# A change to a kernel

A Trainium2 kernel in Tile. Each change is traced through the code before it is run; then its result is given, and at the end why.

## The inputs

From the reference program:

~~~python
D_MODEL = 2048
BATCH = 1
SEQ = 256
DEPTH = 1
N_META = 16
BLOCK = 128
PAD = BLOCK - N_META
EPS = 1e-6
MASK_VALUE = -1e30
FOX_HEADS = 8
FOX_HEAD_DIM = D_MODEL // 16
FOX_WIDTH = FOX_HEADS * FOX_HEAD_DIM
GLA_HEADS = 4
GLA_KEY_WIDTH = D_MODEL // 2
GLA_VAL_WIDTH = D_MODEL
GLA_DK = GLA_KEY_WIDTH // GLA_HEADS
GLA_DV = GLA_VAL_WIDTH // GLA_HEADS
GLA_RANK = 16
GLA_TAU = 16.0
GLA_CHUNK = 64
D_FF = 4 * D_MODEL
SPLITS = (FOX_WIDTH, FOX_WIDTH, FOX_WIDTH, FOX_HEADS,
          GLA_KEY_WIDTH, GLA_KEY_WIDTH, GLA_VAL_WIDTH, GLA_VAL_WIDTH, GLA_RANK,
          D_MODEL, D_MODEL)
D_IN_PROJ = 3 * FOX_WIDTH + FOX_HEADS + 2 * GLA_KEY_WIDTH + 2 * GLA_VAL_WIDTH + GLA_RANK + 2 * D_MODEL
kernel_name = "fox_gla_gated_hybrid_block"
_drawn_inputs = setup_inputs
def setup_inputs(seed: int = 0) -> dict:
    key = jax.random.key(seed)
    ks = jax.random.split(key, 16)
    nrm = lambda k, shape, fan_in: jax.random.normal(k, shape, jnp.float32) * (fan_in ** -0.5)
    gain = lambda k, shape: 1.0 + 0.02 * jax.random.normal(k, shape, jnp.float32)
    return {
        "x": jax.random.normal(ks[0], (BATCH, SEQ, D_MODEL), jnp.float32),
        "meta_tokens": jax.random.normal(ks[1], (N_META, D_MODEL), jnp.float32),
        "norm_mix_g": gain(ks[2], (DEPTH, D_MODEL)),
        "w_in": nrm(ks[3], (DEPTH, D_MODEL, D_IN_PROJ), D_MODEL),
        "b_forget": jax.random.uniform(ks[4], (DEPTH, FOX_HEADS), jnp.float32, 1.0, 5.0),
        "w_alpha2": nrm(ks[5], (DEPTH, GLA_RANK, GLA_KEY_WIDTH), GLA_RANK),
        "b_alpha": 0.01 * jax.random.normal(ks[6], (DEPTH, GLA_KEY_WIDTH), jnp.float32),
        "gla_norm_g": gain(ks[7], (DEPTH, GLA_VAL_WIDTH)),
        "w_o_fox": nrm(ks[8], (DEPTH, FOX_WIDTH, D_MODEL), FOX_WIDTH),
        "w_o_gla": nrm(ks[9], (DEPTH, GLA_VAL_WIDTH, D_MODEL), GLA_VAL_WIDTH),
        "w_out": nrm(ks[10], (DEPTH, D_MODEL, D_MODEL), D_MODEL),
        "norm_mlp_g": gain(ks[11], (DEPTH, D_MODEL)),
        "w_ff1": nrm(ks[12], (DEPTH, D_MODEL, D_FF), D_MODEL),
        "w_ff2": nrm(ks[13], (DEPTH, D_FF, D_MODEL), D_FF),
        "final_norm_g": gain(ks[14], (D_MODEL,)),
    }
def setup_inputs(seed=0):
    import zlib
    import numpy as np
    out = dict(_drawn_inputs(seed))
    spreads = {}
    factors = {'norm_mix_g': 3.667,
     'b_alpha': 8.0,
     'gla_norm_g': 8.0,
     'norm_mlp_g': 11.643,
     'final_norm_g': 7.759}
    for name, (base, spread) in spreads.items():
        noise = np.random.default_rng([zlib.crc32(name.encode()), seed]).standard_normal(out[name].shape)
        drawn = base * np.exp(spread * noise) if base else spread * noise
        out[name] = __import__('jax').numpy.asarray(drawn.astype(out[name].dtype))
    for name, factor in factors.items():
        out[name] = (out[name] * factor).astype(out[name].dtype)
    return out
~~~

## The kernel

This version passes the check below. Parts that the changes do not touch are left out, as marked.

~~~python
from contextlib import ExitStack, nullcontext
import concourse.bass as bass
import concourse.tile as tile
from concourse import mybir
from concourse._compat import with_exitstack
F32 = mybir.dt.float32
F32R = mybir.dt.float32r
BF16 = mybir.dt.bfloat16
I32 = mybir.dt.int32
AF = mybir.ActivationFunctionType
ALU = mybir.AluOpType
AX = mybir.AxisListType
PSUM = bass.MemoryType.PSUM
P = 128
D = 2048
KT = D // P
NM = 16
NT = 256
NA = NM + NT
EPS = 1e-6
FOX_H, FOX_D = 8, 128
GLA_H, GLA_DK, GLA_DV = 4, 256, 512
C = 64
K0 = NM + C
D_FF = 8192
NG = 4
MASKED = -1e30
BIG = 3.0e38
# ... lines 29 to 34 stand in the diff
O_GA, O_GF, O_GG = 9224, 9240, 11288
def stream():
    s = []
    for h in range(GLA_H):
        gates = [("in", O_GR + 512 * h + 128 * i, 0) for i in range(4)]
        keys = [("in", O_GK + 256 * h + 128 * i, 0) for i in range(2)]
        queries = [("in", O_GQ + 256 * h + 128 * i, 0) for i in range(2)]
        s += gates + queries + keys if h == 0 else keys + queries
        s += [("in", O_GV + 512 * h + 128 * i, 0) for i in range(4)]
        if h > 0:
            s += gates
    for h in range(FOX_H):
# ... lines 47 to 55 stand in the diff
        s += [("fox", 128 * j, 0)]
        s += [("gla", 128 * j, 0), ("gla", 128 * (j + 1), 0)]
    s += [("out", 128 * j, 0) for j in range(KT)]
    for g in range(NG):
        s += [("ff1", 2048 * g + 128 * j, 0) for j in range(KT)]
# ... lines 61 to 63 left out
def trunk(ctx: ExitStack, tc: tile.TileContext, hT, w_small, w_all, consts, w_alpha2, out):
    nc = tc.nc
    serial = [0]
    def nm(s):
        serial[0] += 1
        return f"{s}_{serial[0]}"
    const = ctx.enter_context(tc.tile_pool(name="const", bufs=1))
    keep = ctx.enter_context(tc.tile_pool(name="keep", bufs=1))
    wp = ctx.enter_context(tc.tile_pool(name="wp", bufs=5))
    tmp = ctx.enter_context(tc.tile_pool(name="tmp", bufs=2))
    dram = ctx.enter_context(tc.tile_pool(name="dram", bufs=1, space=bass.MemoryType.DRAM))
    pg = ctx.enter_context(tc.tile_pool(name="pg", bufs=3, space=PSUM))
    px = ctx.enter_context(tc.tile_pool(name="px", bufs=5, space=PSUM))
    cum = ExitStack()
    lin = cum.enter_context(tc.tile_pool(name="lin", bufs=1))
    def bank(pool, s):
        return pool.tile([P, 512], F32, tag="bank", name=nm(s))
    waiting = []
    def later(n, fn):
        waiting.append([n, fn])
    def issued():
        for e in list(waiting):
            e[0] -= 1
            if e[0] <= 0:
                waiting.remove(e)
                e[1]()
# ... lines 90 to 92 left out
    chunk = [0]
    HK = KT // 2
    def pair(meta=False, low=False):
        n = HK * P
        w = wp.tile([P, 2 * n + 64], F32R, tag="w", name=nm("w"))
        a, b = (0, 20) if meta else (56, 56) if low else (24, 24)
        return [w[:, at : at + n].rearrange("p (k m) -> p k m", m=P) for at in (a, n + b)]
    def weight_half(c, i, hi=None, meta=False, low=False):
        raw = wp.tile([P, HK * P], F32, tag="raw", name=nm("raw"), bufs=RAW)
        upper, lo = pair(meta, low)
        if hi is None:
            hi = upper
        def step(k0, n):
            k = slice(k0, k0 + n)
            cols = slice(k0 * P, (k0 + n) * P)
            nc.sync.dma_start(raw[:, cols], w_all[c][:, i * HK * P + cols.start : i * HK * P + cols.stop])
            r = raw.rearrange("p (k m) -> p k m", m=P)[:, k, :]
            copied = nc.scalar.copy(hi[:, k, :], r).ins
            nc.vector.tensor_tensor(lo[:, k, :], r, hi[:, k, :].bitcast(F32), op=ALU.subtract)
            return copied
        return hi, lo, step
    def next_weights(keep_hi=None, meta=False, low=False):
# ... lines 115 to 117 left out
        for i in range(2):
            hi, lo, step = weight_half(c, i, None if keep_hi is None else keep_hi[:, HK * i : HK * (i + 1), :], meta, low)
            copied = step(0, HK)
# ... lines 121 to 123 left out
    behind = []
    def made(copied, units=2):
        for e in list(behind):
            e[0] -= units
            if e[0] <= 0:
                behind.remove(e)
                with tc.issue_after(copied):
                    e[1]()
    def wide_weights(c0, q, low=False, pairs=False):
        k0 = 4 * q
        parts = []
        for i in range(2):
            raw = wp.tile([P, HK * P], F32, tag="raw", name=nm("raw"), bufs=RAW)
            hi, lo = (t.rearrange("p k m -> p (k m)").rearrange("p (k c m) -> p k c m", k=2, m=P) for t in pair(low=low))
            r = raw.rearrange("p (c k m) -> p c k m", k=2, m=P)
            cols = slice((k0 + 2 * i) * P, (k0 + 2 * i + 2) * P)
# ... lines 140 to 146 left out
            copied = nc.scalar.copy(hi, r).ins
# ... lines 148 to 151 left out
    def steps(ap):
        return ap.rearrange("p (i a e) -> p a i e", a=4, e=4)
# ... lines 154 to 156 left out
        nc.tensor.matmul(steps(ps), hi, steps(row(x)), start=first, stop=False)
# ... lines 158 to 165 left out
    def gemm2(w, x, k0=0, nk=KT, pool=None, last=None):
        ps = bank(pool or pg, "ps")
        for k in range(nk):
            hi, lo = w(k0 + k)
            if last is None or k < nk - 1:
                mac2(ps, hi, lo, x[:, k], k == 0, k == nk - 1)
            else:
                nc.tensor.matmul(steps(ps), hi, steps(row(x[:, k])), start=False, stop=False)
                nc.tensor.matmul(steps(ps[:, 0:NT]), lo, steps(last), start=False, stop=True)
        issued()
        return ps
    def token_rows(x, n, between=None, nk=KT, **kw):
        pts = [[bank(px, "pt") for _ in range(2)] for _ in range(n)]
        for i, q in [(i, q) for i in range(n) for q in range(nk // 4 - 1)] + [(i, nk // 4 - 1) for i in range(n)]:
            w = wide_weights(chunk[0] + 4 * i, q, **kw)
            for k in range(4 * q, 4 * q + 4):
                hi, lo = w(k)
                for t, ps in enumerate(pts[i]):
                    xh, xl = (x[:, k, o, P * t : P * t + P] for o in range(2))
                    nc.tensor.matmul(steps(ps), xh, steps(hi), start=(k == 0), stop=False)
                    nc.tensor.matmul(steps(ps), xh, steps(lo), start=False, stop=False)
                    nc.tensor.matmul(steps(ps), xl, steps(hi), start=False, stop=(k == nk - 1))
                if between and k == 9:
                    between()
        chunk[0] += 4 * n * nk // KT
        issued()
# ... lines 192 to 204 stand in the diff
                                    both[32 * c : 32 * c + 32, 0:n].rearrange("s (i e) -> s i e", i=4))
# ... lines 206 to 213 stand in the diff
                      for o in range(2))
            split_to(hi, lo, back[:, :, t])
    def gemm_all(w):
        ps = bank(pg, "psa")
        for k in range(KT):
# ... lines 219 to 221 left out
        issued()
        return ps
    def join(ps):
        b = tmp.tile([P, NM], F32, tag="join", name=nm("join"))
        nc.scalar.copy(b, ps[:, NA : NA + NM])
        nc.vector.tensor_tensor(ps[:, 0:NM], ps[:, 0:NM], b, op=ALU.add)
    def total(ps, t=None):
        b = tmp.tile([P, NT], F32, tag="evb", name=nm("evb"), bufs=1)
        nc.scalar.copy(b, ps[:, NT:512])
        if t is None:
            t = tmp.tile([P, NT], F32, tag="evt", name=nm("evt"), bufs=4)
        nc.vector.tensor_tensor(t, ps[:, 0:NT], b, op=ALU.add)
        return t
    def split_to(dst_hi, dst_lo, src):
        nc.scalar.copy(dst_hi, src)
        nc.vector.tensor_tensor(dst_lo, src, dst_hi.bitcast(F32), op=ALU.subtract)
    def split(pool, tag, src, bufs=None):
        kw = {} if bufs is None else {"bufs": bufs}
        hi = pool.tile(list(src.shape), F32R, tag=tag + "h", name=nm(tag + "h"), **kw)
        lo = pool.tile(list(src.shape), F32R, tag=tag + "l", name=nm(tag + "l"), **kw)
# ... lines 242 to 251 left out
    def halves(n):
        return [scratch[0].tile([P, NA], F32R, tag=t, name=nm(t), bufs=1)[:, 0:n] for t in ("csh", "csl")]
    def root_of_sums(y, ps, part, v, scale):
        hi, lo = halves(y.shape[-1])
        split_to(hi, lo, part)
# ... lines 257 to 259 left out
    def root(y, ps, v, r, scale):
        nc.vector.tensor_scalar(v, ps, scale, EPS, op0=ALU.mult, op1=ALU.add)
        nc.vector.tensor_scalar(r.bitcast(I32), v.bitcast(I32), 1, None, op0=ALU.logical_shift_right)
        nc.vector.tensor_scalar(y.bitcast(I32), r.bitcast(I32), -1.0, 1597463007.0, op0=ALU.mult, op1=ALU.add)
        for _ in range(3):
            nc.vector.tensor_tensor(r, y, y, op=ALU.mult)
            nc.vector.scalar_tensor_tensor(r, r, -0.5, v, op0=ALU.mult, op1=ALU.mult)
            nc.vector.scalar_tensor_tensor(y, r, 1.5, y, op0=ALU.add, op1=ALU.mult)
# ... lines 268 to 274 stand in the diff
    x_hi, x_lo = x_row[:, :, 0:NA], x_row[:, :, NA:]
    x = x_row[:, :, NM : NM + 2 * NT].rearrange("p k (o t) -> p k o t", t=NT)
    X_LO = slice(NM, NM + NA)
    cons = const.tile([P, 425], F32, name="cons")
    ident, scan = cons[:, 0:P], cons[:, P : P + NA]
    ggn, ba, bf = cons[:, 400:416], cons[:, 416:424], cons[:, 424:425]
    room = keep.tile([P, KT * 2 * NT + 64], F32, tag="s2", name="room")
    at_room = [0]
    def take(*shape):
        n = 1
        for d in shape:
            n *= d
        ap = room[:, at_room[0] : at_room[0] + n]
        at_room[0] += n
        if len(shape) == 2:
            ap = ap.rearrange("p (a b) -> p a b", b=shape[1])
# ... lines 291 to 298 stand in the diff
    sqs = [take(4, NA) for _ in range(2)]
    acc = take(4, NA)
    meta = take(KT, NM)
    def first_weights(c0, n, k0):
        raw = wp.tile([P, HK * P], F32, tag="raw", name=nm("raw"), bufs=RAW)
        hi, lo = pair()
        r, hi, lo = (t[:, 0 : 2 * n * P].rearrange("p (c k m) -> p c k m", k=2, m=P)
                     for t in (raw, hi.rearrange("p k m -> p (k m)"), lo.rearrange("p k m -> p (k m)")))
        def load(c, m):
            return nc.sync.dma_start(r[:, c : c + m], w_all[c0 + c : c0 + c + m, :, k0 * P : (k0 + 2) * P].rearrange(
                "c p (k m) -> p c k m", m=P))
        def cut(c, m, ks=slice(0, 2)):
            cs = slice(c, c + m)
            i = nc.scalar.copy(hi[:, cs, ks], r[:, cs, ks])
            nc.vector.tensor_tensor(lo[:, cs, ks], r[:, cs, ks], hi[:, cs, ks].bitcast(F32), op=ALU.subtract)
            return i.ins
        return hi, lo, load, cut
    def load_h(eng, k0, n):
        eng.dma_start(h[:, k0 : k0 + n, :], hT[:, k0 : k0 + n, :])
    def square(q):
        sq = acc if q == 0 else sqs[q % 2]
        nc.scalar.activation(sq, h[:, 4 * q : 4 * q + 4, 0:NA], AF.Square)
        if q:
            nc.vector.tensor_tensor(acc, acc, sq, op=ALU.add)
    stages = {}
    def load_stage(s, part):
        c0, n = ((0, 4), (4, 3))[part]
# ... lines 326 to 333 left out
    for cols in (NT, NT, NT, NT):
# ... lines 335 to 339 left out
    for s in range(KT // 2):
# ... lines 341 to 345 left out
        for kk in range(2):
# ... lines 347 to 355 left out
            elif kk == 0:
                for w, n in ((wa, 4), (wb, 3)):
                    copied = w[3](0, n)
        if s == 0:
            wa[3](2, 2)
            for kk in range(2):
                copied = wb[3](0, 3, slice(kk, kk + 1))
        at = [(w[0][:, c], w[1][:, c]) for w, n in ((wa, 4), (wb, 3)) for c in range(n)]
# ... lines 364 to 372 left out
        if s < KT // 2 - 1:
            groups = [range(4), range(4, NF)] if s else [range(2), range(2, 4), range(4, NF)]
            order = [(c, 2 * s + kk, part) for g in groups for kk in range(2) for part in range(2) for c in g]
        else:
            order = [(c, 2 * s + kk, part) for c in range(NF) for kk in range(2) for part in range(2)]
# ... lines 378 to 382 left out
    chunk[0] = NF
# ... lines 384 to 405 left out
    both = take(NA)
# ... lines 407 to 436 left out
        nc.vector.tensor_tensor(four, four, half.unsqueeze(3).to_broadcast([P, 2, 4, C]), op=ALU.subtract)
# ... lines 438 to 460 left out
    def gla_gates(ts):
        sg = att.tile([P, 4, NT], F32, tag="sg", name=nm("sg"))
# ... lines 463 to 468 left out
    def padded(pool, name, cols, dtype=F32):
# ... lines 470 to 473 left out
    NB = NA - 4 * C
# ... lines 475 to 479 left out
    own = lin.tile([C, 4, NB], F32, name="own")
    nc.gpsimd.memset(own, 1.0)
    nc.gpsimd.affine_select(own, own, pattern=[[-NB, 4], [0, NB]], compare_op=ALU.is_ge, fill=0.0, base=0,
                            channel_multiplier=1)
    nc.gpsimd.affine_select(own, own, pattern=[[NB, 4], [1, NB]], compare_op=ALU.is_ge, fill=0.0, base=0,
                            channel_multiplier=-1)
    def gla_head(hd, sg, ready=None):
# ... lines 487 to 543 left out
        def turn(i, vT):
            if not pv:
                pv.extend(bank(px, s) for s in ("p0", "p1"))
            cols = slice(P * i, P * (i + 1))
            nc.tensor.transpose(pv[0][:, cols], vT[:, 0:P], ident)
            nc.tensor.transpose(pv[1][:, cols], vT[:, P : 2 * P], ident)
            if i == 3:
                p2 = bank(px, "p2")[:, 0:P]
                nc.tensor.transpose(p2, vg, ident)
                split_to(*v0, pv[0])
                nc.scalar.copy(v1, pv[1])
                nc.scalar.copy(vz, p2)
# ... lines 556 to 587 left out
        def sums():
# ... lines 589 to 594 left out
                nc.vector.tensor_tensor(oT[:, i, :], oT[:, i, :], st["sg"][:, i, :], op=ALU.mult)
# ... lines 596 to 598 left out
        if sg is None:
            sg = gla_gates(None)
# ... lines 601 to 605 left out
    att = cum.enter_context(tc.tile_pool(name="att", bufs=1, reuse_waits="tile"))
# ... lines 607 to 611 left out
    ps = bank(pg, "psa")
# ... lines 613 to 638 left out
    og = og_tile()
    cum.close()
    branches = ExitStack()
    late = branches.enter_context(tc.tile_pool(name="late", bufs=1, reuse_waits="tile"))
    of = operand(late, "of", FOX_H, at=24)
    fox = ExitStack()
    att = fox.enter_context(tc.tile_pool(name="fox", bufs=2, reuse_waits="tile"))
# ... lines 646 to 657 left out
    def fox_head(hd):
        fk = att.tile([P, NA], F32, tag="fk", name=nm("fk"))
        fq = att.tile([P, NT], F32, tag="fq", name=nm("fq"))
        ps = gemm_all(next_weights(meta=True))
# ... lines 662 to 669 left out
        for dst, src in ((nc0[:, NM:], negc[:, hd, NM : NM + P]), (negc[:, hd, NM + P :],) * 2):
# ... lines 671 to 690 left out
        ps = gemm_all(next_weights(meta=True))
# ... lines 692 to 709 left out
        def turn_p():
            pt = bank(px, "pt")
# ... lines 712 to 719 left out
        def out_v():
# ... lines 721 to 723 left out
            nc.scalar.copy(of[:, hd, 0, :], po[:, 0:NT])
            nc.vector.tensor_tensor(of[:, hd, 1, :], po[:, 0:NT], of[:, hd, 0, :].bitcast(F32),
                                    op=ALU.subtract)
            nc.scalar.copy(og4[:, four], corners(po[:, 0:NT]))
        def out_corners():
            pu = bank(px, "pu")
# ... lines 730 to 732 left out
            nc.scalar.copy(vz, pu[:, 0:P])
            nc.vector.tensor_tensor(pz.rearrange("p (b q) -> p b q", q=NM), same,
                                    pu[:, 2 * P - NM : 2 * P].unsqueeze(1).to_broadcast([P, NC, NM]), op=ALU.mult)
            later(1, lambda: fill_corners(pu, vz, pz))
        def fill_corners(pu, vz, pz):
            nc.tensor.matmul(pu[:, 2 * P : 3 * P], vz, pz, start=True, stop=True)
            nc.vector.tensor_tensor(og4, og4, pu[:, 2 * P : 3 * P].rearrange("p (h c q) -> p h c q", c=2, q=NM),
                                    op=ALU.add)
            hi, lo = (of[:, hd - 3 : hd + 1, o, :].rearrange("p h (c q) -> p h c q", q=P)[:, :, :, P - NM :]
                      for o in range(2))
            split_to(hi, lo, og4)
        later(2, turn_v)
        later(2, turn_p)
        later(3, out_v)
        if four == 3:
# ... lines 748 to 753 stand in the diff
        s = late.tile([P, NT], F32, tag="gate", name=nm("gate"), bufs=5)
        nc.scalar.activation(s, t, AF.Sigmoid)
# ... lines 756 to 807 stand in the diff
            nc.scalar.activation(acc, ht[:, j, :], AF.Square)
        else:
            sq = gat.tile([P, NT], F32, tag="hsq", name=nm("hsq"))
            nc.scalar.activation(sq, ht[:, j, :], AF.Square)
            nc.gpsimd.tensor_tensor(acc, acc, sq, op=ALU.add)
    def add_residual(j, ps):
        b = tmp.tile([P, NT], F32, tag="evb", name=nm("evb"), bufs=1)
        nc.scalar.copy(b, ps[:, NT:512])
        nc.vector.tensor_tensor(ht[:, j, :], ps[:, 0:NT], ht[:, j, :], op=ALU.add)
        nc.vector.tensor_tensor(ht[:, j, :], ht[:, j, :], b, op=ALU.add)
    fast = ExitStack()
# ... lines 819 to 927 stand in the diff
            a_box[g] = operand(keep, "a", at=48, tag="s1")
        return a_box[g]
# ... lines 930 to 940 stand in the diff
    for j in range(KT):
        add_residual(j, gemm2(next_weights(), y))
        nc.scalar.activation(x2[:, j, 0, :], ht[:, j, :], AF.Identity, scale=gain(1, j))
        nc.vector.scalar_tensor_tensor(x2[:, j, 1, :], ht[:, j, :], gain(1, j),
                                       x2[:, j, 0, :].bitcast(F32), op0=ALU.mult, op1=ALU.subtract)
        square_sum(j, acc2)
        if j < 4:
            nc.vector.tensor_scalar(gained[:, NT * j : NT * (j + 1)], ht[:, j, :], gain(1, j), None, op0=ALU.mult)
        if j == 3:
# ... lines 950 to 958 stand in the diff
                    run()
# ... lines 960 to 966 stand in the diff
    parts = ones_tile[:, PARTS_AT : PARTS_AT + 2 * NT]
    unit = ones_tile[:, PARTS_AT + 1024 + 16 : PARTS_AT + 1024 + 16 + 2 * NT]
    nc.gpsimd.memset(unit.bitcast(F32), 1.0)
    def norm2():
        hi, lo = parts[:, 0:NT], parts[:, NT:]
        split_to(hi, lo, acc2)
        v = gat.tile([P, 2], F32, name="r2v", bufs=1)
        ps = bank(px, "pn")
        for t in range(2):
            for n, part in enumerate((hi, lo)):
                nc.tensor.matmul(steps(ps[:, NT * t : NT * t + NT]), part[:, P * t : P * t + P], steps(unit[:, 0:NT]),
                                 start=(t == 0 and n == 0), stop=(t == 1 and n == 1), skip_group_check=True)
        nc.vector.tensor_copy(v, ps[:, 0 : 2 * NT : NT])
# ... lines 980 to 987 stand in the diff
        s = gat.tile([P, NT], F32, tag="hsq", name=nm("asq"))
        nc.vector.tensor_tensor(s, t, t, op=ALU.mult)
        split_to(a[:, f, 0, :], a[:, f, 1, :], s)
    def hidden(a, b, pt, slots, summed=False):
        both = turn_tile()
        u = both[:, 4 * NT :].rearrange("p (t f) -> p t f", t=2)
        def part(t):
            nc.scalar.activation(u[:, t, :], pt[t], AF.Relu, scale=r2[:, t : t + 1])
            nc.scalar.activation(u[:, t, :], u[:, t, :], AF.Square)
            return cells(u[:, t, :])
        def ready(back):
            turned_parts(a, b, back)
            if summed:
                token_sums(s_a, lambda i, t: back[:, 2 * i : 2 * i + 2, t], both[:, 0 : 8 * P])
        turn([lambda t=t: part(t) for t in range(2)], ready, both, slots=slots)
    def gathered(g, b, pt):
        js = slice(4 * b, 4 * b + 4)
        rs = [ht[:, js, P * t : P * t + P] for t in range(2)]
        for r, ps in zip(rs, pt):
            if g == 0:
                nc.scalar.copy(r, cells(ps))
            else:
                nc.vector.tensor_tensor(r, cells(ps), r, op=ALU.add)
        if g < NG - 2:
            return
        def add(back):
            for t in range(2):
                r = ht[:, js, P * t : P * t + P].rearrange("p j (c r) -> p j c r", r=32)
                nc.gpsimd.tensor_tensor(r, r, back[:, :, t], op=ALU.add)
        def reload():
            nc.scalar.dma_start(ht[:, js, :], kept[:, 4 * b * NT : 4 * (b + 1) * NT].rearrange("p (j t) -> p j t", t=NT))
        turn([lambda r=r: r for r in rs], add, turn_tile(), slots=(8, 11, 14), reload=reload)
    def normed(j):
        square_sum(j, acc)
        nc.scalar.activation(ht[:, j, :], ht[:, j, :], AF.Identity, scale=gain(2, j))
        if j == 0:
            tc.keep_in_program_order(nc.scalar.preload_act_table_set("natural_log_exp_and_others"))
    acc = gat.tile([P, NT], F32, tag="acc", name="acc3", bufs=1)
    index = 0
# ... lines 1027 to 1033 stand in the diff
            run()
            if index == 0 and i == 2:
                norm2()
            if i in at and steps_next:
                steps_next[at.index(i)]()
        if index == 1:
            spread()
# ... lines 1041 to 1046 stand in the diff
    for f in range(12, KT):
        relu2(a, f, gemm2(next_weights(low=True), x2))
    for j in range(KT - NL):
        add_residual(j, gemm2(next_weights(low=True), a))
        normed(j)
    whi = keep.tile([P, 8 + NL * KT * P + 56], F32R, tag="s2", name="whi_last")[:, 40 : 40 + NL * KT * P].rearrange(
        "p (n k m) -> p n k m", k=KT, m=P)
    ends = []
    def lower(n):
        j, ps = KT - NL + n, bank(pg if n < 2 else px, "ps")
        w = next_weights(whi[:, n], low=True)
        for k in range(KT):
            nc.tensor.matmul(steps(ps[:, 0:NT]), w(k)[1], steps(a[:, k, 0, :]), start=(k == 0), stop=(k == KT - 1))
        ends.append((j, w, ps))
    def half(t0, between, within=None):
        tok = slice(t0, t0 + P)
# ... lines 1063 to 1091 left out
    def row(i, sqs):
        tok = slice(P * i, P * (i + 1))
        sums = pn[i][:, 0:P]
# ... lines 1095 to 1098 left out
        nc.scalar.activation(y, sums, AF.Ln, scale=1.0 / D, bias=eps)
# ... lines 1100 to 1137 left out
def kernel(**inputs):
# ... lines 1139 to 1151 left out
    blocks = stream()
    w_all = np.empty((len(blocks), P, D), f32)
    for i, (name, c, r) in enumerate(blocks):
        m = mats[name]
        dst = w_all[i].reshape(P, KT, P)
# ... lines 1157 to 1164 left out
    hT = np.concatenate([a["meta_tokens"], a["x"][0]], axis=0).T
    gains = np.stack([a["norm_mix_g"][0], a["norm_mlp_g"][0], a["final_norm_g"]], axis=1)
# ... lines 1167 to 1189 left out
~~~

## The check

Each version is built for the chip and then run in the instruction-level simulator with its race detector on. The run must end, and the outputs must be finite and agree with the reference within bounds. A version can fail by a data race, a semaphore race, a deadlock, NaN or inf, wrong values, a read of memory that it has not written, or a refusal by the build. The simulator fills memory that was never written with NaN and refuses most reads of bytes that still belong to an earlier tile. Tile gives a tile its slot at its first write; tiles of one tag take their slots in the order in which the code first writes them, while other ready work may be reordered; a deadlock over slots is found when the kernel is built. The race detector takes semaphore waits and drains, with what follows from them, as order. Queue order serves between TensorE's matmuls and transposes, except in the row-tile case below; on another engine it does not order a compute instruction's write after an earlier compute instruction's read, whatever the distance. It also counts as data races, when nothing orders them, two engines on one PSUM bank and 32-partition quadrant, reads included; two matmuls from different row tiles of one tiling mode into one bank and quadrant; and two Pool instructions in which different Q7 cores both read or both write the same 16 partitions, the cores being counted from each operand's start partition. A wait on an engine's compute instruction covers its earlier compute instructions. Most reads of SBUF or PSUM bytes last written under another tensor's name are refused, padding included.

## Change 1, to the kernel above

~~~diff
--- before.py
+++ after.py
@@ -29,6 +29,7 @@
 RAW = 5
 NL = 4
 SUMS_AT = 32
+SX_AT = 0
 PARTS_AT = 56
 O_FQ, O_FK, O_FV, O_FF = 0, 1024, 2048, 3072
 O_GQ, O_GK, O_GV, O_GR = 3080, 4104, 5128, 7176
@@ -47,9 +48,9 @@
         s += [("in", o + 128 * h, 0) for o in (O_FK, O_FQ, O_FV)]
     s += [("in", o + 128 * j, 0) for j in (12, 13, 14) for o in (O_GF, O_GG)][0:5]
     for b in range(3):
-        s += [("in", o + 128 * j, 0) for o in (O_GF, O_GG) for j in range(4 * b, 4 * b + 4)]
+        s += [("gla", 128 * j, 0) for j in range(4 * b, 4 * b + 4)]
+        s += [("in", o + 128 * j, 0) for o in (O_GG, O_GF) for j in range(4 * b, 4 * b + 4)]
         s += [("fox", 128 * j, 0) for j in range(4 * b, 4 * b + 4, 2)]
-        s += [("gla", 128 * j, 0) for j in range(4 * b, 4 * b + 4)]
     for j in (12, 14):
         if j == 14:
             s += [("in", o, 0) for o in (O_GG + 128 * 14, O_GF + 128 * 15, O_GG + 128 * 15)]
@@ -192,13 +193,12 @@
         return pts
     def cells(ap):
         return ap.rearrange("p (j m) -> p j m", m=P)
-    def turn(rows, then, both, into=None, slots=(10, 12, 14), reload=None):
+    def turn(rows, then, both, far=None, slots=(10, 12, 14), reload=None):
         n = 4 * NT
         for t, r in enumerate(rows):
             nc.vector.transpose(both[:, 0:n].rearrange("p (i t j r) -> p t i j r", i=4, t=2, r=32)[:, t],
                                 r().rearrange("p j (i s) -> p i j s", i=4, s=32))
-        back = both[:, n:] if into is None else into
-        there = dram.tile([P, n], F32, tag="there", name=nm("there"), bufs=2)
+        there = far or dram.tile([P, n], F32, tag="there", name=nm("there"), bufs=2)
         def away():
             for c in range(4):
                 nc.scalar.dma_start(there.rearrange("(i s) (c e) -> c s i e", i=4, c=4)[c],
@@ -206,8 +206,12 @@
         behind.append([slots[0], away])
         if reload:
             behind.append([slots[0], reload])
-        behind.append([slots[1], lambda: nc.scalar.dma_start(back, there)])
-        behind.append([slots[2], lambda: then(back.rearrange("p (c t j r) -> p j t c r", c=4, t=2, r=32))])
+        if far is None:
+            back = both[:, n:]
+            behind.append([slots[1], lambda: nc.scalar.dma_start(back, there)])
+            behind.append([slots[2], lambda: then(returned(back))])
+    def returned(back):
+        return back.rearrange("p (c t j r) -> p j t c r", c=4, t=2, r=32)
     def turned_parts(dst, b, back):
         for t in range(2):
             hi, lo = (dst[:, 4 * b : 4 * b + 4, o, P * t : P * t + P].rearrange("p j (c r) -> p j c r", r=32)
@@ -268,7 +272,7 @@
     def operand(pool, name, nk=KT, at=0, **kw):
         t = pool.tile([P, at + nk * 2 * NT], F32R, name=nm(name), **kw)
         return t[:, at:].rearrange("p (k o t) -> p k o t", o=2, t=NT)
-    h = keep.tile([P, KT, NA + 3], F32, name="h")
+    h = keep.tile([P, KT, NA + 3], F32, tag="h", name="h")
     ROW = 576
     x_row = keep.tile([P, 0 + KT * ROW + 24], F32R, tag="s1", name="x")[:, 0 : 0 + KT * ROW].rearrange(
         "p (k r) -> p k r", r=ROW)[:, :, 0 : 2 * NA]
@@ -291,8 +295,9 @@
         return ap
     wsm = take(KT, 40)
     wa2 = take(1024)
+    residual = [h]
     def gain(i, k):
-        return h[:, k, NA + i : NA + i + 1]
+        return residual[0][:, k, NA + i : NA + i + 1]
     NF = 7
     warm = bank(px, "warm")
     first_ps = [bank(pg if c < 3 else px, "ps") for c in range(NF)]
@@ -748,6 +753,15 @@
             later(3, out_corners)
     for hd in range(FOX_H):
         fox_head(hd)
+    def token_sums(dst, src, temp):
+        v = temp.rearrange("p (s k m) -> p s k m", s=4, m=P)
+        c, d = (v[:, i].rearrange("p k (c r) -> p k c r", r=32) for i in (0, 1))
+        s3, s4 = (v[:, i].rearrange("p k (c r) -> p k c r", r=32) for i in (2, 3))
+        nc.vector.tensor_tensor(c, src(0, 1), src(1, 1), op=ALU.add)
+        nc.vector.tensor_tensor(s3, src(0, 0), src(0, 1), op=ALU.subtract)
+        nc.vector.tensor_tensor(d, c, src(0, 0), op=ALU.subtract)
+        nc.vector.tensor_tensor(s4, src(1, 0), d, op=ALU.subtract)
+        split_to(dst[:, :, :, 0, :], dst[:, :, :, 1, :], v)
     def gate(**kw):
         t = total(gemm2(next_weights(), x, **kw))
         nc.gpsimd.tensor_tensor(t, t, rbt, op=ALU.mult)
@@ -756,52 +770,207 @@
         return s
     x_end = late.tile([P, NT + 64], F32R, name="x_end")[:, 32 : 32 + NT]
     nc.scalar.copy(x_end, x[:, KT - 1, 0, :])
-    r1 = late.tile([P, 2], F32, name="r1")
+    r1_row = late.tile([P, 6], F32, name="r1")
+    r1 = r1_row[:, 0:2]
     line1 = dram.tile([1, NT], F32, name="line1")
     for t in range(2):
         nc.sync.dma_start(line1[:, P * t : P * t + P], rbt[0:1, P * t : P * t + P])
         nc.sync.dma_start(r1[:, t : t + 1], line1[:, P * t : P * t + P].rearrange("o p -> p o"))
+    s_x = keep.tile([P, 16 * P + 64], F32R, tag="h", name="s_x")[:, SX_AT : SX_AT + 16 * P].rearrange(
+        "p (s k o m) -> p s k o m", k=2, o=2, m=P)
+    gains = r1_row[:, 2:6].unsqueeze(2)
+    v4, v4s = (wp.tile([P, HK * P], F32, tag="raw", name=nm("raw"), bufs=RAW) for _ in range(2))
+    v4 = v4.rearrange("p (k m) -> p k m", k=4)
+    nc.sync.dma_start(v4, hT[:, 0:4, NM:NA])
+    nc.sync.dma_start(gains, hT[:, 0:4, NA : NA + 1])
+    nc.vector.tensor_tensor(v4, v4, gains.to_broadcast([P, 4, NT]), op=ALU.mult)
+    v4 = v4.rearrange("p k (t c r) -> p k t c r", t=2, r=32)
+    token_sums(s_x, lambda i, t: v4[:, 2 * i : 2 * i + 2, t], v4s)
     ahead = [gate(last=x_end if i == 4 else None) for i in range(5)]
     flush()
     fox.close()
     mix = ExitStack()
     mp = mix.enter_context(tc.tile_pool(name="mix", bufs=1, reuse_waits="tile"))
-    yf = mp.tile([P, KT, NT], F32, name="yf")
-    turned = []
-    def columns(b):
-        s = [mp.tile([P, 2, 512], F32, tag="s" + g, name=nm("s" + g)) for g in "fg"]
-        for u in s:
-            for t, ps in enumerate(token_rows(x, 1, low=True)[0]):
+    yf = mp.tile([P, 4, NT], F32, name="yf")
+    def fetched(c0, k0, hold=None, pairs=False):
+        if hold:
+            raw = hold_pool[0].tile([P, HK * P], F32, tag=hold, name=nm(hold))
+        else:
+            raw = wp.tile([P, HK * P], F32, tag="raw", name=nm("raw"), bufs=RAW)
+        cols = slice(k0 * P, (k0 + 2) * P)
+        if pairs:
+            for c in range(2):
+                nc.sync.dma_start(raw[:, HK * P // 2 * c : HK * P // 2 * (c + 1)].rearrange("p (h e) -> p h e", h=2),
+                                  w_all[c0 + c].rearrange("p (h e) -> p h e", h=2)[:, :, cols])
+            return raw
+        nc.sync.dma_start(raw.rearrange("p (c k m) -> p c k m", k=2, m=P),
+                          w_all[c0 : c0 + 4, :, cols].rearrange("c p (k m) -> p c k m", m=P))
+        return raw
+    def cut(raw, low=False):
+        hi, lo = (t.rearrange("p k m -> p (k m)").rearrange("p (k c m) -> p k c m", k=2, m=P) for t in pair(low=low))
+        r = raw.rearrange("p (c k m) -> p k c m", k=2, m=P)
+        copied = nc.scalar.copy(hi, r).ins
+        nc.vector.tensor_tensor(lo, r, hi.bitcast(F32), op=ALU.subtract)
+        made(copied, 1)
+        return [t.rearrange("p k c m -> p k (c m)") for t in (hi, lo)]
+    def less(dst, a, b):
+        nc.vector.tensor_tensor(dst, a, b, op=ALU.subtract)
+    hold_pool = [None]
+    def product_into(ps, xs, w, start=False):
+        for k in range(2):
+            hi, lo = w[0][:, k, :], w[1][:, k, :]
+            xh, xl = xs(k, 0), xs(k, 1)
+            for i, (l, r) in enumerate(((xh, hi), (xh, lo), (xl, hi))):
+                nc.tensor.matmul(steps(ps), l, steps(r), start=start and k == 0 and i == 0, stop=False,
+                                 skip_group_check=True)
+    def tokens(x, t, k0):
+        return lambda k, o: x[:, k0 + k, o, P * t : P * t + P]
+    def pair_of(f1, x, sums, evict, even, by_rows=False, low=False):
+        f2 = f1 + 4
+        pools = dict(x=px, v=px, y=pg, z=pg) if low else dict(x=px, v=px, y=px, z=px) if even else dict(
+            x=pg, v=pg, y=pg, z=px)
+        banks, got = {}, {}
+        def bk(n):
+            if n not in banks:
+                banks[n] = bank(pools[n], "b" + n)
+            return banks[n]
+        def product(n, xs, w, start=False):
+            product_into(bk(n), xs, w, start)
+        def own(t, k0):
+            return tokens(x, t, k0)
+        def split_of(raw):
+            return cut(raw, low)
+        def summed(i):
+            return lambda k, o: sums[:, i, k, o, :]
+        def plain(f, k0):
+            w = split_of(fetched((f1, f2)[f], k0))
+            for t in (0, 1):
+                product("yxzv"[2 * f + t], own(t, k0), w)
+        def held():
+            got["b"], got["c"] = fetched(f2, 0, "hb"), fetched(f2, 2, "hc")
+        def step1():
+            r11 = fetched(f1, 0)
+            w = split_of(r11)
+            got["a"] = hold_pool[0].tile([P, HK * P], F32, tag="ha", name=nm("ha"))
+            less(got["a"], got["b"], r11)
+            product("x", own(0, 0), w, True)
+            nc.scalar.copy(bk("y"), bk("x"))
+        def step2():
+            w = split_of(got["a"])
+            less(got["a"], got["c"], got["a"])
+            product("v", summed(0), w, True)
+            less(got["b"], got["c"], got["b"])
+            got["m5"] = hold_pool[0].tile([P, 512], F32, tag="m5", name=nm("m5"))
+            nc.scalar.copy(got["m5"], bk("v"))
+        def step3():
+            got["21"] = fetched(f1, 2)
+            product("x", summed(1), split_of(got["a"]))
+            nc.vector.tensor_tensor(bk("z"), bk("x"), got["m5"], op=ALU.add)
+        def step4():
+            less(got["a"], got["21"], got["a"])
+            product("y", own(0, 2), split_of(got["21"]))
+        def step5():
+            product("x", summed(2), split_of(got["b"]))
+            nc.vector.tensor_tensor(bk("v"), bk("x"), got["m5"], op=ALU.add)
+        def step6():
+            product("z", summed(3), split_of(got["c"]))
+        def step7():
+            product("x", own(1, 2), split_of(got["a"]))
+        def out(f):
+            evict(f, [bk(n) for n in ("yx", "zv")[f]])
+        if by_rows:
+            order = [(f, k) for k0 in (4, 8) for f in (0, 1) for k in (k0, k0 + 2)]
+            order += [(0, 12), (0, 14), (1, 12), (1, 14)]
+        else:
+            order = [(f, k) for f in (0, 1) for k in range(4, KT, 2)]
+        def rest(f, k0):
+            plain(f, k0)
+            if k0 == KT - 2:
+                out(f)
+        return [held, step1, step2, step3, step4, step5, step6, step7], [lambda e=e: rest(*e) for e in order]
+    A0 = chunk[0]
+    def columns():
+        hold_pool[0] = mp
+        waiting_rows, far, made_s = {}, [], {}
+        def lone(b, which, k0):
+            key = (which, b)
+            if k0 == 0:
+                waiting_rows[key] = [bank(pg if which == "gla" else px, which), bank(px, which)]
+            src, c0 = (og, A0 + 14 * b) if which == "gla" else (of, A0 + 14 * b + 12)
+            w = cut(fetched(c0, k0, pairs=which == "fox"), True)
+            for t, ps in enumerate(waiting_rows[key]):
+                product_into(ps, tokens(src, t, k0), w, k0 == 0)
+            if which == "fox" and k0 == 6:
+                joined(b)
+        def gated(b, f, pt):
+            g = "gf"[f]
+            u = made_s[b, g] = mp.tile([P, 2, 512], F32, tag="s" + g, name=nm("s" + g))
+            for t, ps in enumerate(pt):
                 nc.scalar.activation(u[:, t, :], ps, AF.Sigmoid, scale=r1[:, t : t + 1])
-        for u, src, nk in ((s[0], of, 8), (s[1], og, KT)):
-            for t, ps in enumerate(token_rows(src, 1, nk=nk, low=True, pairs=nk < KT)[0]):
-                nc.vector.tensor_tensor(u[:, t, :], ps, u[:, t, :], op=ALU.mult)
-        for t in range(2):
-            nc.vector.tensor_tensor(s[0][:, t, :], s[0][:, t, :], s[1][:, t, :], op=ALU.add)
-        turn([lambda t=t: cells(s[0][:, t, :]) for t in range(2)], lambda back: turned.append((b, back)),
-             s[1].rearrange("p t f -> p (t f)"), yf[:, 4 * b : 4 * b + 4].rearrange("p j t -> p (j t)"))
-    for b in range(3):
-        columns(b)
+            if g == "g":
+                for t, ps in enumerate(waiting_rows["gla", b]):
+                    nc.vector.tensor_tensor(u[:, t, :], ps, u[:, t, :], op=ALU.mult)
+        def joined(b):
+            sf, sg = made_s[b, "f"], made_s[b, "g"]
+            for t, ps in enumerate(waiting_rows["fox", b]):
+                nc.vector.tensor_tensor(sf[:, t, :], ps, sf[:, t, :], op=ALU.mult)
+            for t in range(2):
+                nc.vector.tensor_tensor(sf[:, t, :], sf[:, t, :], sg[:, t, :], op=ALU.add)
+            far.append(dram.tile([P, 4 * NT], F32, tag="far", name=nm("far"), bufs=3))
+            turn([lambda t=t: cells(sf[:, t, :]) for t in range(2)], None, sg.rearrange("p t f -> p (t f)"),
+                 far=far[b], slots=(8,))
+        made_pairs = [pair_of(A0 + 14 * b + 4, x, s_x, lambda f, pt, b=b: gated(b, f, pt), True, low=True)
+                      for b in range(3)]
+        work = []
+        for b in range(3):
+            work += [lambda b=b, k=k: lone(b, "gla", k) for k in range(0, KT, 2)]
+            work += made_pairs[b][1]
+            work += [lambda b=b, k=k: lone(b, "fox", k) for k in range(0, KT // 2, 2)]
+        at = {}
+        for n, i in enumerate((-1, 0, 2, 3, 4, 5, 6, 7)):
+            at.setdefault(i, []).append(made_pairs[0][0][n])
+        for b in (1, 2):
+            for n, i in enumerate((-3, -2, 0, 2, 3, 4, 6, 7)):
+                at.setdefault(24 * b + i, []).append(made_pairs[b][0][n])
+        for run in at[-1]:
+            run()
+        for i, run in enumerate(work):
+            run()
+            for step in at.get(i, []):
+                step()
+            issued()
+        chunk[0] += 42
+        backs = [mp.tile([P, 4 * NT], F32, tag=t, name=nm("back")) for t in ("ha", "hb", "hc")]
+        for b in (0, 1):
+            nc.scalar.dma_start(backs[b], far[b])
+        behind.append([11, lambda: nc.scalar.dma_start(backs[2], far[2])])
+        return backs
+    backs = columns()
+    residual[0] = keep.tile([P, KT, NA + 3], F32, tag="h", name="h2")
+    def reload_h(k0):
+        nc.sync.dma_start(residual[0][:, k0 : k0 + 4, :], hT[:, k0 : k0 + 4, :])
     for j0 in (12, 14):
         gates = ahead[0:4] if j0 == 12 else [ahead[4]] + [gate() for _ in range(3)]
         w = next_weights()
+        reload_h(2 * (j0 - 12))
+        reload_h(2 * (j0 - 12) + 8)
         for j in range(2):
             t = total(gemm2(w, of, k0=8 * j, nk=8))
             nc.vector.tensor_tensor(gates[2 * j], gates[2 * j], t, op=ALU.mult)
         for j in range(2):
             t = total(gemm2(next_weights(), og))
             nc.vector.tensor_tensor(t, gates[2 * j + 1], t, op=ALU.mult)
-            nc.vector.tensor_tensor(yf[:, j0 + j, :], gates[2 * j], t, op=ALU.add)
+            nc.vector.tensor_tensor(yf[:, j0 - 12 + j, :], gates[2 * j], t, op=ALU.add)
     y = operand(keep, "y", at=16, tag="s1")
-    for b, back in turned:
-        turned_parts(y, b, back)
+    for b, back in enumerate(backs):
+        turned_parts(y, b, returned(back))
     for j in range(12, KT):
-        split_to(y[:, j, 0, :], y[:, j, 1, :], yf[:, j, :])
+        split_to(y[:, j, 0, :], y[:, j, 1, :], yf[:, j - 12, :])
     mix.close()
     branches.close()
     gat = ctx.enter_context(tc.tile_pool(name="gat", bufs=2, reuse_waits="tile"))
     scratch[0] = gat
-    ht = h[:, :, NM:NA]
+    ht = residual[0][:, :, NM:NA]
     x2 = operand(keep, "x2", at=24, tag="s2")
     def square_sum(j, acc):
         if j == 0:
@@ -819,109 +988,12 @@
     fp = fast.enter_context(tc.tile_pool(name="fast", bufs=1, reuse_waits="tile"))
     def turn_tile():
         return gat.tile([P, KT * P], F32, tag="o", name=nm("turn"))
-    def token_sums(dst, src, temp):
-        v = temp.rearrange("p (s k m) -> p s k m", s=4, m=P)
-        c, d = (v[:, i].rearrange("p k (c r) -> p k c r", r=32) for i in (0, 1))
-        s3, s4 = (v[:, i].rearrange("p k (c r) -> p k c r", r=32) for i in (2, 3))
-        nc.vector.tensor_tensor(c, src(0, 1), src(1, 1), op=ALU.add)
-        nc.vector.tensor_tensor(s3, src(0, 0), src(0, 1), op=ALU.subtract)
-        nc.vector.tensor_tensor(d, c, src(0, 0), op=ALU.subtract)
-        nc.vector.tensor_tensor(s4, src(1, 0), d, op=ALU.subtract)
-        split_to(dst[:, :, :, 0, :], dst[:, :, :, 1, :], v)
     def sums_tile(name):
         t = fp.tile([P, 16 * P + 64], F32R, name=name)
         return t[:, SUMS_AT : SUMS_AT + 16 * P].rearrange("p (s k o m) -> p s k o m", k=2, o=2, m=P)
     s_x2, s_a = sums_tile("s_x2"), sums_tile("s_a")
     gained = turn_tile()
     kept = dram.tile([P, KT * NT], F32, name="kept")
-    def fetched(c0, k0, hold=None):
-        if hold:
-            raw = fp.tile([P, HK * P], F32, tag=hold, name=nm(hold))
-        else:
-            raw = wp.tile([P, HK * P], F32, tag="raw", name=nm("raw"), bufs=RAW)
-        nc.sync.dma_start(raw.rearrange("p (c k m) -> p c k m", k=2, m=P),
-                          w_all[c0 : c0 + 4, :, k0 * P : (k0 + 2) * P].rearrange("c p (k m) -> p c k m", m=P))
-        return raw
-    def cut(raw):
-        hi, lo = (t.rearrange("p k m -> p (k m)").rearrange("p (k c m) -> p k c m", k=2, m=P) for t in pair())
-        r = raw.rearrange("p (c k m) -> p k c m", k=2, m=P)
-        copied = nc.scalar.copy(hi, r).ins
-        nc.vector.tensor_tensor(lo, r, hi.bitcast(F32), op=ALU.subtract)
-        made(copied, 1)
-        return [t.rearrange("p k c m -> p k (c m)") for t in (hi, lo)]
-    def less(dst, a, b):
-        nc.vector.tensor_tensor(dst, a, b, op=ALU.subtract)
-    pair_count = [0]
-    def pair_of(x, sums, evict, by_rows=False):
-        f1 = chunk[0]
-        f2 = f1 + 4
-        chunk[0] += 8
-        even = pair_count[0] % 2 == 0
-        pair_count[0] += 1
-        pools = dict(x=px, v=px, y=px, z=px) if even else dict(x=pg, v=pg, y=pg, z=px)
-        banks, got = {}, {}
-        def bk(n):
-            if n not in banks:
-                banks[n] = bank(pools[n], "b" + n)
-            return banks[n]
-        def product(n, xs, w, start=False):
-            ps = bk(n)
-            for k in range(2):
-                hi, lo = w[0][:, k, :], w[1][:, k, :]
-                xh, xl = xs(k, 0), xs(k, 1)
-                for i, (l, r) in enumerate(((xh, hi), (xh, lo), (xl, hi))):
-                    nc.tensor.matmul(steps(ps), l, steps(r), start=start and k == 0 and i == 0, stop=False,
-                                     skip_group_check=True)
-        def own(t, k0):
-            return lambda k, o: x[:, k0 + k, o, P * t : P * t + P]
-        def summed(i):
-            return lambda k, o: sums[:, i, k, o, :]
-        def plain(f, k0):
-            w = cut(fetched((f1, f2)[f], k0))
-            for t in (0, 1):
-                product("yxzv"[2 * f + t], own(t, k0), w)
-        def held():
-            got["b"], got["c"] = fetched(f2, 0, "hb"), fetched(f2, 2, "hc")
-        def step1():
-            r11 = fetched(f1, 0)
-            w = cut(r11)
-            got["a"] = fp.tile([P, HK * P], F32, tag="ha", name=nm("ha"))
-            less(got["a"], got["b"], r11)
-            product("x", own(0, 0), w, True)
-            nc.scalar.copy(bk("y"), bk("x"))
-        def step2():
-            w = cut(got["a"])
-            less(got["a"], got["c"], got["a"])
-            product("v", summed(0), w, True)
-            less(got["b"], got["c"], got["b"])
-            got["m5"] = fp.tile([P, 512], F32, tag="m5", name=nm("m5"))
-            nc.scalar.copy(got["m5"], bk("v"))
-        def step3():
-            got["21"] = fetched(f1, 2)
-            product("x", summed(1), cut(got["a"]))
-            nc.vector.tensor_tensor(bk("z"), bk("x"), got["m5"], op=ALU.add)
-        def step4():
-            less(got["a"], got["21"], got["a"])
-            product("y", own(0, 2), cut(got["21"]))
-        def step5():
-            product("x", summed(2), cut(got["b"]))
-            nc.vector.tensor_tensor(bk("v"), bk("x"), got["m5"], op=ALU.add)
-        def step6():
-            product("z", summed(3), cut(got["c"]))
-        def step7():
-            product("x", own(1, 2), cut(got["a"]))
-        def out(f):
-            evict(f, [bk(n) for n in ("yx", "zv")[f]])
-        if by_rows:
-            order = [(f, k) for k0 in (4, 8) for f in (0, 1) for k in (k0, k0 + 2)]
-            order += [(0, 12), (0, 14), (1, 12), (1, 14)]
-        else:
-            order = [(f, k) for f in (0, 1) for k in range(4, KT, 2)]
-        def rest(f, k0):
-            plain(f, k0)
-            if k0 == KT - 2:
-                out(f)
-        return [held, step1, step2, step3, step4, step5, step6, step7], [lambda e=e: rest(*e) for e in order]
     a_box = {}
     def operand_a(g):
         if g not in a_box:
@@ -930,11 +1002,16 @@
     def pairs():
         for g in range(NG):
             for p in range(1 if g == NG - 1 else 2):
-                yield (g, p), lambda: pair_of(x2, s_x2, lambda f, pt, g=g, p=p: hidden(
+                yield (g, p), lambda: pair_of(blocks(), x2, s_x2, lambda f, pt, g=g, p=p: hidden(
                     operand_a(g), 2 * p + f, pt, (7, 10, 13) if (g, f) == (NG - 1, 1) else (8, 11, 14),
-                    g < NG - 1 and p + f == 0))
+                    g < NG - 1 and p + f == 0), p == 0)
             for p in range(0 if g == NG - 1 else 2):
-                yield None, lambda: pair_of(operand_a(g), s_a, lambda f, pt, g=g, p=p: gathered(g, 2 * p + f, pt), p == 0)
+                yield None, lambda: pair_of(blocks(), operand_a(g), s_a, lambda f, pt, g=g, p=p: gathered(g, 2 * p + f, pt), p == 0, p == 0)
+    hold_pool[0] = fp
+    ff = [chunk[0] + KT]
+    def blocks():
+        ff[0] += 8
+        return ff[0] - 8
     coming = pairs()
     first_pair = next(coming)
     acc2 = gat.tile([P, NT], F32, tag="acc", name="acc2", bufs=1)
@@ -950,9 +1027,7 @@
             g4 = gained[:, 0 : 4 * NT].rearrange("p (j t c r) -> p j t c r", j=4, t=2, r=32)
             token_sums(s_x2, lambda i, t: g4[:, 2 * i : 2 * i + 2, t], gained[:, 4 * NT :])
         if j == 3:
-            c, chunk[0] = chunk[0], chunk[0] + KT - 1 - j
             steps_now, rest_now = first_pair[1]()
-            chunk[0] = c
         if j in (3, 5, 8, 11):
             for step in {3: slice(0, 1), 5: slice(1, 3), 8: slice(3, 5), 11: slice(5, 7)}[j], :
                 for run in steps_now[step]:
@@ -960,7 +1035,6 @@
         if j % 4 == 3:
             nc.scalar.dma_start(kept[:, NT * (j - 3) : NT * (j + 1)].rearrange("p (j t) -> p j t", t=NT),
                                 ht[:, j - 3 : j + 1, :])
-    chunk[0] += 8
     r2 = gat.tile([P, 2], F32, name="r2", bufs=1)
     r2b = keep.tile([P, NT], F32, tag="rb", name="r2b")
     ones_tile = turn_tile().bitcast(F32R)
@@ -980,8 +1054,8 @@
         root(r2, v, v, gat.tile([P, 2], F32, name="r2r", bufs=1), 1.0 / D)
     def spread():
         line = dram.tile([1, NT], F32, name="line")
-        nc.sync.dma_start(line.rearrange("o (t p) -> p (o t)", t=2), r2)
-        nc.sync.dma_start(r2b, line.to_broadcast([P, NT]))
+        nc.gpsimd.dma_start(line.rearrange("o (t p) -> p (o t)", t=2), r2)
+        nc.gpsimd.dma_start(r2b, line.to_broadcast([P, NT]))
     def relu2(a, f, ps):
         t = total(ps)
         nc.vector.scalar_tensor_tensor(t, t, 0.0, r2b, op0=ALU.max, op1=ALU.mult)
@@ -1027,7 +1101,7 @@
     while rest_now:
         key, make = next(coming, (None, None))
         steps_next, rest_next = make() if make else ([], [])
-        at = (0, 1, 2, 3, 4, 5, 7, 9) if index % 4 == 2 else (0, 2, 3, 4, 5, 7, 9, 10)
+        at = {1: (0, 3, 4, 5, 6, 8, 9, 10), 2: (0, 1, 2, 3, 4, 5, 7, 9)}.get(index % 4, (0, 2, 3, 4, 5, 7, 9, 10))
         if index == 0:
             steps_now[7]()
         for i, run in enumerate(rest_now):
@@ -1041,6 +1115,7 @@
         issued()
         rest_now, index = rest_next, index + 1
     a = operand_a(NG - 1)
+    chunk[0] = ff[0]
     fast.close()
     tail = ctx.enter_context(tc.tile_pool(name="tail", bufs=2, reuse_waits="tile"))
     hidden(a, 2, *token_rows(x2, 1), slots=(5, 8, 10))
~~~

### Trace

1. Hunks in order.
 - `SX_AT = 0` is added.
 - Stream: each b now holds 4 gla, 4 GG, 4 GF and 2 fox blocks.
 - `turn` loses `into` and gains `far`; `returned` is new.
 - `h` gets tag "h", and `gain` reads `residual[0]`.
 - `token_sums` moves up. `r1_row` [P,6] is new, with `s_x` (keep, tag "h") and `v4`, `v4s` (tag raw).
 - `columns` is rewritten with `lone`, `pair_of`, `gated` and `joined`, using px/pg banks, mp tags sf, sg, ha, hb, hc, m5 and DRAM tag far.
 - `h2` (tag "h") is reloaded from `hT`, and `yf` shrinks to 4.
 - `pair_of` takes `f1` and `even`; `blocks`/`ff` replace `chunk` bookkeeping.
 - `spread` moves to gpsimd DMAs; `at` gets a third tuple; `chunk[0] = ff[0]` is added.

2. Do the block indices match the stream? One b holds 4+4+4+2 = 14 blocks. `A0 + 14 * b` is gla, `+4` is f1 = GG, `+8` is f2 = GF and `+12` is fox. `g = "gf"[f]` agrees: f=0 is GG. `chunk[0] += 42` = 3*14. The "out" loop then takes KT=16 blocks, and `ff = [chunk[0] + KT]` is evaluated before that loop, so it points at ff1. Each `blocks()` adds 8 in make order, as the removed `chunk[0] += 8` did. `chunk[0] = ff[0]` comes before `token_rows` takes blocks. These indices agree.

3. Fox fetch: `w_all[c0 + c]` as (h e) has e=1024; k0 = 0,2,4,6 gives columns up to 1024. raw[512c..] holds h=0,1 of 256 each, so column block 2c+h lies at 256*(2c+h), which is the "(c k m)" that `cut` reads. Every byte of raw is written. Closed.

4. Tag "h", one slot: h, then s_x, then h2. Does anything read h after s_x is written? The printed readers are `load_h`, `square` and gain(0, ·), all before the fox heads. The new code fetches `hT[:, 0:4, NM:NA]` and the gain column NA from DRAM instead. `ht` and gain(1), gain(2) come after `residual[0]` is replaced. `reload_h` runs with k0 = 0, 8 (j0=12), then 4, 12 (j0=14): all 16 k-tiles and all NA+3 columns. s_x is last read in step6 of b=2, before the first reload. Lines between are left out and carry no printed reader.

5. Is s_x fully written before it is read? `token_sums` writes v[:,0] (c), v[:,1] (d), v[:,2] and v[:,3], 4*2*128 = 1024 = HK*P. `split_to` fills o=0 and o=1 over 16*P words. v4 is 4*256 = 1024 words by DMA, and `gains` is written by its own DMA into r1_row[:, 2:6], apart from r1. The lambda sees the rearranged v4. The sums use k-tiles 0..3, the tiles steps 1 to 7 multiply; plain products cover 4..15. Complete.

6. PSUM slots, pg=3, px=5.
 - b=0: i=0 writes gla (pg+px); step1 writes x (px) and y (pg). Step2 at i=2 writes v (px). Step3 at i=3 writes z (pg). So pg = gla, y, z = 3 and px = 3.
 - i=13 evicts f=0 and i=19 evicts f=1; fox takes two px at i=20.
 - b=1: held at 21, step1 at 22 (x, y), gla and step2 at 24, step3 at 26. px at most fox 2 + x + gla + v = 5; pg = y, gla, z = 3. `joined` at i=23 releases fox without needing a later bank.
 - b=2 repeats this. No cycle over banks appears.

7. Written bits: y is filled by `nc.scalar.copy(bk("y"), bk("x"))` and z by VectorE, then matmuls with start False add. The Trainium skill's PSUM page says such writes leave the bits alone, so each column's bit must be set by an earlier matmul. Could a pg bank have clear bits? `join` reads ps[:, NA:NA+NM], which suggests gemm_all may stop at column 288 and leave the rest of its bank clear; its matmul lines are left out. After the heads, five `gate` products go through pg, each starting with a full 512-column matmul, and three slots taken in turn are all covered. gla then writes 512 columns too. In b=1,2 every pg bank has had a full write. This rests on slots being taken in turn, so it stays a residual doubt.

8. v begins with start True over 512 columns, and so does x. In the first MLP pair all four banks are px, whose last users (gla, x, v, fox) wrote all 512. `pn` sets both halves. Odd pairs use pg after gemm2. `even` passed as p == 0 reproduces the old alternation: 0,1,0,1 per g, and g=3 has p=0 only.

9. Holds, bufs=1: hb and hc of b=1 are fetched at i=21, after their last reads in b=0's step5 (hb) and step6 (hc). ha is written in step1 after step7 of the earlier b. m5 is last read in step5. Each older tile has its reader emitted first, so slots release without a cycle. raw: r11 and "21" live for only a few steps out of five slots.

10. `turn` with far: transposes write sg, then `away` is queued with 8 units. After i=23 eight cuts pass by about i=29, well before `gated` writes the next sg at 24+13=37. far[0] and far[1] are thus written before backs[0] and backs[1] load. For b=2, `away` has 8 and the load 11; 9 next_weights follow in the two j0 trips, and the removed code needed 14 units in the same stretch. The order 8 before 11 holds for DRAM, with the semaphore from Tile; so backs[2] is written before `turned_parts`. `returned` has the same pattern as before. backs in ha, hb, hc are 1024 words, the tags' size.

11. Legality: every VectorE op has at most one PSUM input (`bk("x")` with m5, `ps` with u). GpSimd gets only DMAs between SBUF and DRAM in `spread`, both traced for dependencies. `at` for index%4==1 has eight entries below 12, so all eight next steps run. Space in mix: yf falls from 16 to 4 KiB while ha, hb, hc, m5 add 14 KiB, so 2 KiB net; the total cannot be formed.

12. Values: f1 and f2 use the scheme of the MLP pairs; r1 scales the sigmoid per token row as before. y takes 0..11 from backs and 12..15 from yf[:, j - 12], written at j0 - 12 + j. x is read by the last gates before y takes tag s1.

13. Forecast: no fault was met. The riskiest new access is the accumulation onto engine-written y and z in pg; the five full-width `gate` products before `columns()` close it, given slot turns. A pass is expected.

Verdict before the run: it passes the check (chance of passing: 75 in 100).

### Result

The version passed the check. It also gave the right result on a Trainium2 chip.

## Why change 1 passed

A near version read memory that it had not written, or went out of bounds:

~~~text
RuntimeError: Attempt to read data for sbuf tensor h2_7390 (id: 865) accessed memory that's potentially conflicting with
  - s_x_5526 (line 779, id: 630)
~~~

From that version to this one:

~~~diff
--- before.py
+++ after.py
@@ -828,5 +828,6 @@
     def pair_of(f1, x, sums, evict, even, by_rows=False, low=False):
         f2 = f1 + 4
-        pools = dict(x=px, v=px, y=px, z=px) if even else dict(x=pg, v=pg, y=pg, z=px)
+        pools = dict(x=px, v=px, y=pg, z=pg) if low else dict(x=px, v=px, y=px, z=px) if even else dict(
+            x=pg, v=pg, y=pg, z=px)
         banks, got = {}, {}
         def bk(n):
@@ -895,5 +896,5 @@
             key = (which, b)
             if k0 == 0:
-                waiting_rows[key] = [bank(pg, which) for _ in range(2)]
+                waiting_rows[key] = [bank(pg if which == "gla" else px, which), bank(px, which)]
             src, c0 = (og, A0 + 14 * b) if which == "gla" else (of, A0 + 14 * b + 12)
             w = cut(fetched(c0, k0, pairs=which == "fox"), True)
@@ -952,6 +953,6 @@
         gates = ahead[0:4] if j0 == 12 else [ahead[4]] + [gate() for _ in range(3)]
         w = next_weights()
-        reload_h(j0 - 12)
-        reload_h(j0 - 4)
+        reload_h(2 * (j0 - 12))
+        reload_h(2 * (j0 - 12) + 8)
         for j in range(2):
             t = total(gemm2(w, of, k0=8 * j, nk=8))
~~~

The easiest place to break was tag "h", whose single slot now holds `h`, then `s_x`, then `h2`. Once `s_x` has used the slot, every `h2` word that is read must have been written again under its own name. The check states the rule: most reads of bytes last written under another tensor's name are refused.

`reload_h(2 * (j0 - 12))` and `reload_h(2 * (j0 - 12) + 8)` start at k-tiles 0 and 8 when j0 is 12, and at 4 and 12 when j0 is 14. With four tiles each they cover all 16, including the gain columns.

The near version's `reload_h(j0 - 12)` and `reload_h(j0 - 4)` start at 0, 8, 2 and 10. They load tiles 0 to 5 and 8 to 13, and leave out 6, 7, 14 and 15. A tile has NA + 3 = 275 words, so tiles 6 and 7 are words 1650 to 2199. `s_x` writes 2048 words from the slot's start, so the message names `h2` against `s_x`. The refused read is likely `add_residual` at j = 6. Tiles 14 and 15 lie past `s_x`; their outcome is not run.

The trace in hindsight. Step 4 decided it: it ran `reload_h` with 0, 8, 4 and 12 and found all 16 tiles and all NA+3 columns.

One statement there is false. "The printed readers are `load_h`, `square` and gain(0, ·)" lists a writer, since `load_h` is `eng.dma_start(h[:, k0 : k0 + n, :], hT...)`. It also counts gain(0, ·) as printed, but the printed lines call `gain` only with 1 and 2.

Step 4 also rests on left-out lines for `h`. Step 7 guessed that pg slots are taken in turn, and step 10 relied on the units inside `next_weights`, whose lines are left out. The pass and the right result on the chip settle these doubts for this build: the accumulation onto engine-written `y` and `z` gave right values, and `backs[2]` arrived in time.

To carry over. When a change lends a long-lived tensor's slot to another tensor and then reloads it, list the tile indices that each reload call covers on every trip and compare their union with all the tiles later read.
